# A change to a kernel

A Trainium2 kernel in raw Bass. Each change is traced through the code before it is run; then its result is given, and at the end why.

## The inputs

From the reference program:

~~~python
D_MODEL = 1024
BATCH = 1
SEQ = 256
DEPTH = 4
CHUNK = 64
N_MIXERS = 3
N_RET = (DEPTH + 2) // 3
N_CONV = (DEPTH + 1) // 3
N_SB = DEPTH // 3
RET_HEADS = 4
RET_DK = D_MODEL // RET_HEADS
RET_DV = 2 * D_MODEL // RET_HEADS
ROPE_BASE = 10000.0
CONV_WIDTH = 31
SB_HEADS = 16
SB_DH = D_MODEL // SB_HEADS
SB_BLOCK = 128
D_FF = 4 * D_MODEL
EPS = 1e-6
DEPTH_2 = 2
CONV_WIDTH_2 = D_MODEL
CONV_K = 3
POOL_WIDTH = D_MODEL
POOL_GROUPS = 4
POOL_WINDOWS = (2, 4, 8, 16)
N_HEADS = 16
N_KV_HEADS = 4
HEAD_DIM = D_MODEL // N_HEADS
WINDOW = 128
BLOCK = 128
N_BUCKETS = 32
MAX_DISTANCE = 128
N_BRANCHES = 3
D_FF_2 = -(-8 * D_MODEL // (3 * 256)) * 256
NEG_INF = -1e30
Q_WIDTH = N_HEADS * HEAD_DIM
KV_WIDTH = N_KV_HEADS * HEAD_DIM
IN_SIZES = (CONV_WIDTH_2, CONV_WIDTH_2, CONV_WIDTH_2, POOL_WIDTH, Q_WIDTH, KV_WIDTH, KV_WIDTH,
            D_MODEL, D_MODEL, D_MODEL)
IN_TOTAL = sum(IN_SIZES)
_drawn_inputs = setup_inputs
def setup_inputs(seed=0):
    out = dict(first_inputs(seed))
    for name, value in second_inputs(seed + 1).items():
        if name != "x":
            out[name + "_2"] = value
    return out
def setup_inputs(seed=0):
    import zlib
    import numpy as np
    out = dict(_drawn_inputs(seed))
    spreads = {}
    factors = {'ret_gn_b': 4.958,
     'conv_pw1_b': 7.506,
     'conv_dw_b': 3.756,
     'conv_ln_w': 3.452,
     'conv_ln_b': 7.954,
     'conv_pw2_b': 4.692,
     'sb_q_norm': 8.0,
     'sb_k_norm': 8.0,
     'pool_scale_2': 5.308,
     'attn_sink_2': 8.0,
     'g_ffn_2': 3.052,
     'g_final_2': 8.071,
     'rel_bias_2': 3.796}
    for name, (base, spread) in spreads.items():
        noise = np.random.default_rng([zlib.crc32(name.encode()), seed]).standard_normal(out[name].shape)
        drawn = base * np.exp(spread * noise) if base else spread * noise
        out[name] = __import__('jax').numpy.asarray(drawn.astype(out[name].dtype))
    for name, factor in factors.items():
        out[name] = (out[name] * factor).astype(out[name].dtype)
    return out
~~~

## The kernel

This version passes the check below. Parts that the changes do not touch are left out, as marked.

~~~python
import numpy as np
import concourse.bass as bass
from concourse import mybir
F32 = mybir.dt.float32
F32R = mybir.dt.float32r
ALU = mybir.AluOpType
WITH_SQRT, WITH_EXP_AND_LN, WITH_SILU = 3, 6, 18
ACT = mybir.ActivationFunctionType
AX = mybir.AxisListType
P = 128
D = 1024
SEQ = 256
# ... lines 13 to 16 left out
RET_HEADS, RET_DK, RET_DV, CHUNK = 4, 256, 512, 64
# ... lines 18 to 25 left out
FFN1_CHUNKS = 8
FFN2_CHUNKS = D_FF2 // 256
# ... lines 28 to 31 left out
    at, n = {}, 0
    for name, size in sizes:
        at[name] = n
        n += size
    return at, n
def constant_tables():
# ... lines 38 to 46 left out
    half = RET_DK // 2
    inv = (f(10000.0) ** (-np.arange(half, dtype=f) / f(half))).astype(f)
    ang = (np.arange(SEQ, dtype=f)[:, None] * inv[None, :]).astype(f)
    out["rope"] = np.concatenate(
        [a.reshape(2, P, half).transpose(1, 0, 2).reshape(P, -1) for a in (np.cos(ang), np.sin(ang))],
        axis=1).astype(f)
    before = s < t
# ... lines 54 to 57 left out
    for w in POOL_WINDOWS:
# ... lines 59 to 61 left out
        mats.append(m.reshape(2, P, SEQ).transpose(1, 0, 2).reshape(P, -1))
# ... lines 63 to 77 left out
def lay_out_weights(a):
    out = []
    def unit(*pieces):
        out.extend(piece.reshape(-1) for piece in pieces)
# ... lines 82 to 84 left out
    def cols(w, first, second=None):
        second = first + 256 if second is None else second
        unit(rows_on_partitions(w[:, first:first + 256]), rows_on_partitions(w[:, second:second + 256]))
    def tokens(w, first, second=None):
        second = first + 256 if second is None else second
        w = np.concatenate([w[:, first:first + 256], w[:, second:second + 256]], axis=1)
        unit(rows_on_partitions(w[:D // 2]), rows_on_partitions(w[D // 2:]))
    def rows(w):
# ... lines 93 to 99 left out
    def row_units(w):
        for i in range(0, w.shape[0], 512):
            rows(w[i:i + 512])
    def mlp1(i):
        for kind, t in ffn_order(FFN1_CHUNKS):
            if kind == "A":
                (tokens if t == 0 else cols)(a["ffn_w1"][i], 512 * t)
            else:
                rows(a["ffn_w2"][i][512 * t:512 * t + 512])
    def retention(j):
        w, wo = a["ret_w_in"][j], a["ret_w_out"][j]
        token_units(w[:, :2 * D])
        for h in range(RET_HEADS + 1):
# ... lines 113 to 115 left out
            if h > 0:
                rows(wo[RET_DV * (h - 1):RET_DV * h])
    def hybrid(j):
# ... lines 119 to 141 left out
        for kind, t in ffn_order(FFN2_CHUNKS):
            if kind == "A":
                (tokens if t == 0 else cols)(a["w_gu_2"][j], 256 * t, D_FF2 + 256 * t)
            else:
                rows(a["w_down_2"][j][256 * t:256 * t + 256])
# ... lines 147 to 154 left out
    for half in range(2):
        for part in range(3):
            tokens(w, D * part + 512 * half)
# ... lines 158 to 176 left out
def unit_widths():
    mlp1 = [UNIT] * (2 * FFN1_CHUNKS)
    mlp2 = [UNIT if kind == "A" else UNIT // 2 for kind, _ in ffn_order(FFN2_CHUNKS)]
# ... lines 180 to 182 left out
class Place:
# ... lines 184 to 192 left out
        self.row = 0
        self.it = None
        self.per = {}
# ... lines 196 to 207 left out
    def at(self, value, name, times=1, over=1):
        if self.it is None:
            return value
        return value + self.it * (self.per[name] * times // over)
    def due(self, name, n=1):
        assert self.it is None
# ... lines 214 to 216 left out
    before = S.counts()
    with engine.Fori(0, count) as it:
        S.it, S.per = it, per
        body()
    S.it = None
# ... lines 222 to 224 left out
def mlp_walk(engine, S, chunks, per, first, step, last):
    first()
    step(True)
    loops, rest = divmod(chunks - 2, 2)
    def body():
        step(False)
        step(False)
    repeat(engine, S, loops, per, body)
    if rest:
        step(False)
    last()
def build_program(nc, stream, columns, stacked_taps, u_rows, x_in, rows, tables, rel_bias, bias_rows, scratch, out):
# ... lines 237 to 241 left out
    with ctx:
        def sb(name, shape, dt=F32):
            return ctx.enter_context(nc.sbuf_tensor(name, shape, dt))
        def sem(name):
            return ctx.enter_context(nc.semaphore(name))
# ... lines 247 to 269 left out
        acc = ctx.enter_context(nc.psum_tensor("acc", [P, 2, D], F32))
# ... lines 271 to 274 left out
        piece_used = sem("piece_used")
# ... lines 276 to 294 left out
        last_root = sem("last_root")
        taps_ready = sem("taps_ready")
        taps_in = sem("taps_in")
        stacked = [sem(f"stacked{i}") for i in range(4)]
        u_stored = sem("u_stored")
        summed = sem("summed")
        xs_ready = sem("xs_ready")
        qk_ready = sem("qk_ready")
        scores_ready = sem("scores_ready")
        gated_ready = sem("gated_ready")
        conv_ready = sem("conv_ready")
        added = sem("added")
        conv_gated = sem("conv_gated")
        mean_ready = sem("mean_ready")
        delta_ready = sem("delta_ready")
        centred = sem("centred")
        squared = sem("squared")
        normed = sem("normed")
        softplus_ready = sem("softplus_ready")
        weights_ready = sem("weights_ready")
        max_ready = sem("max_ready")
        exp_ready = sem("exp_ready")
        z_full = sem("z_full")
        z_drained = sem("z_drained")
        turned_full = sem("turned_full")
        turned_drained = sem("turned_drained")
        out_full = sem("out_full")
        out_drained = sem("out_drained")
        opened = sem("opened")
        x_full = sem("x_full")
        x_drained = sem("x_drained")
        y_full = sem("y_full")
        y_drained = sem("y_drained")
        bias_product = sem("bias_product")
        bias_vec = sem("bias_vec")
        vec = sem("vec")
        sca = sem("sca")
        x_in_place = [sem(f"x_in_place{a}") for a in range(2)]
        loaded = sem("loaded")
        cols_in = sem("cols_in")
        first_gain_in = sem("first_gain_in")
        quarter_in = [sem(f"quarter_in{i}") for i in range(2)]
        quarter_hi = sem("quarter_hi")
        quarter_lo = sem("quarter_lo")
        root_primed = sem("root_primed")
        table = sem("table")
        gn_rows = sem("gn_rows")
        bias_in = [sem(f"bias_in{i}") for i in range(2)]
        row_in = sem("row_in")
        three_hi = sem("three_hi")
        three_lo = sem("three_lo")
        zeroed = sem("zeroed")
        warm_in = sem("warm_in")
        stored = sem("stored")
        released = sem("released")
        WARM = hid_both[:, 0, 0, 0:P].bitcast(F32)
        IDLE = acc[:, 1, 512:512 + P]
        block = ctx.enter_context(nc.Block())
        def place_of(u, piece):
            return slice(piece * UNIT // 2, piece * UNIT // 2 + widths[u] // 2)
        def quarter(n):
            return slice(n * UNIT // 4, (n + 1) * UNIT // 4)
        def parts(u, piece, n):
            return [w[u % 2][:, place_of(u, piece)].rearrange("p (k n) -> p k n", n=n) for w in (w_hi, w_lo)]
        def colv(name, i, n=1):
            return cols[:, col_at[name] + i:col_at[name] + i + n]
        def four(s):
            return slice(4 * s, 4 * s + 4)
        def tiles(ap, t=SEQ):
            return ap.rearrange("p (k t) -> p k t", t=t)
        R_Q, R_K = tiles(work[:, 0:2048]), tiles(work[:, 2048:4096])
        R_DECAY = work[:, 4096:5632].rearrange("p (h t) -> p h t", h=RET_HEADS)
        R_COS, R_SIN = (work[:, a:a + 256].rearrange("p (a d) -> p a d", a=2) for a in (5632, 5888))
        R_GAIN = work[:, 6144:6656].rearrange("p (g d) -> p g d", g=2)
        R_V = work[:, 10240:12288].rearrange("p (b a d) -> p b a d", b=2, a=2)
        R_SG = work[:, 8192:10240].rearrange("p (b a d) -> p b a d", b=2, a=2)
        R_S = work[:, 7680:8064]
        R_GN = work[:, 12288:13312].rearrange("p (g d) -> p g d", g=2)
        R_N = work[:, 13312:14336].rearrange("p (a d) -> p a d", a=2)
        R_T = work[:, 14336:15360].rearrange("p (a d) -> p a d", a=2)
        R_ROT = work[:, 6656:7680].rearrange("p (a d) -> p a d", a=2)
        UW = SEQ + SHIFTS * STEPS - 1
        XW = SEQ + SHIFTS * (STEPS - 1)
        C_U = tiles(work[:, 0:KT * UW], UW)
        C_Y, C_SQ = tiles(work[:, 2304:4352]), tiles(work[:, 4352:6400])
        C_NEG, C_DELTA, C_DSQ = (val[:, 1, a:a + SEQ] for a in (256, 512, 768))
        C_GATE = tiles(gate[:].rearrange("p b n -> p (b n)"))
        C_MEAN = work[:, 6400:6528]
        C_M = work[:, 6528:6784]
        C_B = work[:, 6784:7808]
        C_T = tiles(work[:, 8192:8704])
        C_TAPS = work[:, 7808:8000].rearrange("p (n s) -> p n s", n=len(STACKED_TILES))
        C_EYE = work[:, 8064:8096]
        C_STAT = work[:, 10240:16384].rearrange("p (n b s c) -> p n b s c", n=len(STACKED_TILES), b=SHIFTS, s=STEPS)
        C_X = [region[:, SHIFTS * XW * i:SHIFTS * XW * (i + 1)].rearrange("p (b t) -> p b t", b=SHIFTS)
               for region, i in ((hid_both[:].rearrange("p h k t -> p (h k t)").bitcast(F32), 0),
                                 (hid_both[:].rearrange("p h k t -> p (h k t)").bitcast(F32), 1),
                                 (hid_both[:].rearrange("p h k t -> p (h k t)").bitcast(F32), 2),
                                 (val[:].rearrange("p b n -> p (b n)"), 0))]
        S_Q, S_K = (tiles(work[:, a:a + 2048]) for a in (0, 2048))
        S_V = work[:, 4096:6144].rearrange("p (a d) -> p a d", a=2)
        S_MASK = work[:, 6144:6528]
        S_TRI, S_ONES = work[:, 6528:6656], work[:, 6656:6784]
        S_GAIN = work[:, 6784:6912].rearrange("p (g d) -> p g d", g=2)
        S_Z, S_L = (work[:, a:a + 3072].rearrange("p (b h t) -> p b h t", b=4, h=2) for a in (10240, 13312))
        S_X = {name: n for n, name in enumerate(("q0", "k0", "z0", "z1", "z2", "z3", "q1", "k1"))}
        S_Y = {name: n for n, name in enumerate(("s0", "o0", "s1", "o1", "s2", "o2", "s3", "o3"))}
        S_PAIR = {name: n for n, name in enumerate(("z4", "z5", "z6", "s4", "z7", "s5", "o4", "s6", "o5", "s7", "o6", "o7"))}
        H_MERGED = work[:, 0:2048].rearrange("p (i n) -> p i n", i=2)
        H_UP = work[:, 2048:4096].rearrange("p (a d) -> p a d", a=2)
# ... lines 405 to 420 left out
        def wide(n):
            return slice(512 * n, 512 * n + 512)
        B_HOT, B_REL, B_VEC = work[:, 15360:15872], work[:, 8064:8192], work[:, 15872:16384]
        TABLES_BIAS, TABLES_RET, TABLES_CONV, TABLES_SB, TABLES_SINK, TABLES_POOL = 6, (6, 15), 7, 11, (16, 18), (17, 19)
        CONV_FIRST = 16 + 2 * FFN1_CHUNKS
# ... lines 426 to 428 left out
        def _(sp):
            S = Place()
            def load():
# ... lines 432 to 434 left out
                for piece in range(2):
                    rows_n = P * n // D
                    row = S.at(S.row, "row")
                    src = stream[row:row + rows_n, :] if S.it is None else stream[bass.ds(row, rows_n), :]
# ... lines 439 to 450 left out
            def mlp(chunks, width):
                def step(first):
                    load()
                    load()
                mlp_walk(sp, S, chunks, {"u": 4, "row": 2 * P * (UNIT + width) // D}, load, step, load)
# ... lines 456 to 458 left out
            for piece in range(2):
                src = stream[2 * P * piece:2 * P * (piece + 1), :].rearrange("(p a) n -> p a n", a=2)
                sp.dma_start(raw[0][:, quarter(2 * piece)], src[:, 0, :]).then_inc(quarter_in[piece], 16)
                sp.dma_start(raw[0][:, quarter(2 * piece + 1)], src[:, 1, :]).then_inc(arrived[0][piece], 16)
# ... lines 463 to 468 left out
            for mixer_units in (14, 6, 8, 16):
                loads(mixer_units)
                mlp(FFN1_CHUNKS, UNIT)
            for layer in range(2):
# ... lines 473 to 475 left out
                mlp(FFN2_CHUNKS, UNIT // 2)
# ... lines 477 to 483 left out
        def _(pool):
# ... lines 485 to 494 left out
            def gain_row(chunks):
                S.c += chunks
                pool.wait_ge(act_lo_done, S.c - 1)
                fetch(val[:, S.c % 2, :], row_of(rows["gains"][S.due("gains") - 1, :]), gain_in)
# ... lines 499 to 502 left out
            def retention(j):
# ... lines 504 to 508 left out
                fetch(R_GAIN[:, 0, :], row_of(rows["ret_q_norm"][j, :]))
                fetch(R_GAIN[:, 1, :], row_of(rows["ret_k_norm"][j, :]))
                fetch(work[:, 4096:5632], tables["decay"])
                if j:
                    gain_row(FFN1_CHUNKS)
# ... lines 514 to 516 left out
                for h in range(RET_HEADS):
                    if h:
                        region_free()
                    fetch(R_GN[:, 0, :], row_of(rows["ret_gn_w"][j, RET_DV * h:RET_DV * (h + 1)]), gn_rows)
                    fetch(R_GN[:, 1, :], row_of(rows["ret_gn_b"][j, RET_DV * h:RET_DV * (h + 1)]), gn_rows)
# ... lines 522 to 551 left out
            fetch(C_B, row_of(rows["conv_pw2_b"][0, :]))
# ... lines 553 to 556 left out
            for part in range(4):
                hs = slice(4 * part, 4 * part + 4)
# ... lines 559 to 562 left out
            gain_row(FFN1_CHUNKS)
# ... lines 564 to 568 left out
            fetch(S_GAIN[:, 0, :], row_of(rows["sb_q_norm"][0, :]))
            fetch(S_GAIN[:, 1, :], row_of(rows["sb_k_norm"][0, :]))
            zero(S_ONES, 1.0)
            gain_row(FFN1_CHUNKS)
# ... lines 573 to 576 left out
            fetch(ROW, row_of(rows["final_norm"]), row_in)
            pool.wait_ge(stored, 80)
            flat = scratch.rearrange("h t r -> h (t r)")
            for layer in range(2):
                if layer:
                    region_free()
                fetch(work[:, 15880:15912], row_of(rows["sink"][layer, :]))
# ... lines 584 to 592 left out
                gain_row(FFN2_CHUNKS if layer else FFN1_CHUNKS)
# ... lines 594 to 600 left out
            fetch(ROW, row_of(rows["g_final"]), row_in)
        @block.tensor
        def _(pe):
            S = Place()
            mm, tr = nc.tensor.matmul, nc.tensor.transpose
            row_norm_next = [False]
            halves = []
            def open_piece(piece, n):
                pe.wait_ge(lo_done, S.at(2 * S.u + 1 + piece, "u", 2))
                return parts(S.u, piece, n)
            def close(last, pieces=1):
                last.then_inc(piece_used, pieces)
# ... lines 613 to 617 left out
            def open_ring():
# ... lines 619 to 621 left out
                return acc[:, (S.q - 1) % 2, :]
# ... lines 623 to 627 left out
            def three(o, a_hi, a_lo, b_hi, b_lo, start, stop):
                mm(o, a_hi, b_hi, start=start, stop=False)
                mm(o, a_hi, b_lo, start=False, stop=False)
                return mm(o, a_lo, b_hi, start=False, stop=stop)
            def unit_f(a_hi=act_hi, a_lo=act_lo, middle=None, quarters=None):
                o = open_pair()
                for piece in range(2):
                    h, l = open_piece(piece, 2 * P)
                    for n in range(2):
                        if n == 1 and quarters is not None:
                            quarters(piece)
                        b = (2 * piece + n) * SEQ
                        for k in range(KT):
                            last = three(o[:, b:b + SEQ], h[:, k, n * P:(n + 1) * P], l[:, k, n * P:(n + 1) * P],
                                         a_hi[:, k, :], a_lo[:, k, :], k == 0, k == KT - 1)
                    close(last)
                    if piece == 0 and middle is not None:
                        middle()
                S.u += 1
            def unit_both(both=act, quarter=None, middle=None, quarters=None):
                for piece in range(2):
                    o = open_pair()
                    h, l = open_piece(piece, 2 * P)
                    by_bank = quarters is None and (piece == 1 or quarter is None)
                    for k in range(KT if by_bank else 0):
                        for n in range(2):
                            mm(tiles(o[:, 512 * n:512 * n + 512]), h[:, k, n * P:(n + 1) * P], both[:, :, k, :],
                               start=k == 0, stop=False)
                        for n in range(2):
                            last = mm(o[:, 512 * n:512 * n + SEQ], l[:, k, n * P:(n + 1) * P], both[:, 0, k, :],
                                      start=False, stop=k == KT - 1)
                    for n in range(0 if by_bank else 2):
                        if (piece, n) == (0, 1) and quarter is not None:
                            quarter()
                        if n == 1 and quarters is not None:
                            quarters(piece)
                        b, cs = 512 * n, slice(n * P, (n + 1) * P)
                        for k in range(KT):
                            mm(tiles(o[:, b:b + 512]), h[:, k, cs], both[:, :, k, :], start=k == 0, stop=False)
                            last = mm(o[:, b:b + SEQ], l[:, k, cs], both[:, 0, k, :], start=False, stop=k == KT - 1)
                    close(last)
                    if piece == 0 and middle is not None:
                        middle()
                S.u += 1
            def unit_t(middle=None, quarters=None, by_half=False):
                o = open_pair()
                for piece in range(2):
                    h, l = open_piece(piece, 512)
                    for a in range(2):
                        if a == 1 and quarters is not None:
# ... lines 678 to 682 left out
                        if by_half and (piece, a) == (1, 0):
                            last.then_inc(token_half, 1)
                    close(last)
                    if piece == 0 and middle is not None:
                        middle()
                S.u += 1
            def keep_busy(m, n):
                for _ in range(n):
                    mm(IDLE, m, m, start=True, stop=True)
            def turn_half(a, g):
                o = halves[a]
                pe.wait_ge(xs_ready, S.due("xs_ready"))
                for k in range(4 * g, 4 * g + 4):
                    last = tr(o[:, P * k:P * (k + 1)], xs[:, a, P * k:P * (k + 1)], ident[:])
                last.then_inc(norm_turned, 1)
            def first_half():
                halves[:] = [open_pair()]
                turn_half(0, 0)
                turn_half(0, 1)
            def first_unit(mode, turn_at=5, by_half=False):
                halves.append(open_pair())
                if mode == "F":
                    o = [acc[:, a, 0:512] for a in range(2)]
                else:
                    both = open_pair()
                    o = [both[:, 512 * a:512 * (a + 1)] for a in range(2)]
                pieces = []
                for a in range(2):
                    for k in range(KT):
                        if k % 4 == 0:
                            await_chunks(1)
                            if a == 0 and S.u == 0:
                                pe.wait_ge(quarter_lo, k // 4 + 1)
                                pieces.append(parts(0, k // 4, 512))
                            elif a == 0:
                                pieces.append(open_piece(k // 4, 512))
                        if a == 0 and S.u == 0 and k % 4 == 2:
                            pe.wait_ge(lo_done, k // 4 + 1)
                        h, l = pieces[k // 4]
                        last = three(o[a], act_hi[:, k, P * a:P * a + P],
                                     act_lo[:, k, P * a:P * a + P], h[:, k % 4, :], l[:, k % 4, :],
                                     k == 0, k == KT - 1)
                        if by_half and (a, k) == (0, KT - 1):
                            last.then_inc(token_half, 1)
                        if a == 0 and k in (turn_at, turn_at + 1):
                            turn_half(1, k - turn_at)
                close(last, 2)
                S.u += 1
                if mode == "F":
                    halves[:] = [open_pair()]
            def turn_first():
                pe.wait_ge(first_copied, S.due("first_copied"))
                transpose_into(halves[0], xs[:, 0, :].rearrange("p (a d) -> p a d", a=2))
            def unit_r(a_hi, a_lo, at, k_n, first, final, quarter=None, by_half=False, last_tile=None):
                def add(a, n, i, h, l):
# ... lines 738 to 744 stand in the diff
                            if (n, a) == (1, 1) and quarter is not None:
                                quarter()
                            if by_half and n == 0:
                                await_chunks(1)
                            for i in range(k_n):
                                last = add(a, n, i, h, l)
                        close(last)
                else:
                    pieces = []
                    for a in range(2):
                        if by_half:
                            await_chunks(1)
                        for n in range(2):
                            if a == 0:
                                pieces.append(open_piece(n, 512))
                            for i in range(k_n):
                                if (a, n, i) == (0, 0, 3) and last_tile is not None:
                                    last_tile()
                                last = add(a, n, i, *pieces[n])
                                if (a, n, i) == (1, 1, 0) and k_n == 4 and not row_norm_next[0]:
                                    first_half()
                            if (a, n) != (1, 1):
                                last.then_inc(acc_quarter, 1)
                    close(last, 2)
                S.u += 1
                if final and k_n != 4 and not row_norm_next[0]:
                    first_half()
            def transposes(src):
                transpose_into(open_pair(), src)
                return S.p - 1
            def transpose_into(o, src):
                for f in range(4):
                    for a in range(2):
                        last = tr(o[:, f * SEQ + P * a:f * SEQ + P * a + P], src[:, a, f * P:(f + 1) * P], ident[:])
                last.then_inc(pair_full, 1)
            def mul_b(k_n, first, final):
                await_chunks(1)
                unit_r(hid_hi, hid_lo, 4 * ((S.c - 1) % 2), k_n, first, final)
            def mlp1():
                def step(first):
                    unit_both(quarter=turn_first if first else None)
                    mul_b(4, first, False)
                mlp_walk(pe, S, FFN1_CHUNKS, {"u": 4, "p": 4, "c": 2}, lambda: first_unit("F"), step,
                         lambda: mul_b(4, False, True))
            def mlp2():
                def step(first):
                    unit_both(quarter=turn_first if first else None)
                    mul_b(2, first, False)
                mlp_walk(pe, S, FFN2_CHUNKS, {"u": 4, "p": 4, "c": 2}, lambda: first_unit("F"), step,
                         lambda: mul_b(2, False, True))
            def retention(with_bias):
                def turn_gated():
                    pe.wait_ge(gated_ready, S.due("gated_ready"))
                    transposes(R_N)
                uses = []
                for i in range(4):
                    if i == 0:
                        first_unit("T", 3 if with_bias else 5, by_half=True)
                    else:
                        if i == 3 and with_bias:
                            pe.wait_ge(table, 16 * TABLES_BIAS)
                            pe.wait_ge(zeroed, 2)
                            mm(acc[:, 0, 0:512], B_REL, B_HOT, start=True, stop=True).then_inc(bias_product, 1)
                        unit_t(by_half=True)
                        pe.wait_ge(qk_ready, S.due("qk_ready"))
                        uses.append(transposes(R_ROT))
                def last_turn(piece):
                    if piece == 1:
                        pe.wait_ge(qk_ready, S.due("qk_ready"))
                        uses.append(transposes(R_ROT))
                for h in range(RET_HEADS + 1):
                    if h < RET_HEADS:
                        v_use = S.p
                        unit_t(quarters=last_turn if h == 0 else None, by_half=True)
                    if h == 0:
                        for use in uses:
                            await_drained(use)
                    elif h < RET_HEADS:
                        turn_gated()
                    if h < RET_HEADS:
                        o = open_pair()
                        for s in range(2):
                            to, frm = (slice(0, SEQ), slice(0, SEQ)) if s == 0 else (slice(SEQ, SEQ + P), slice(P, SEQ))
                            for f in (2 * h, 2 * h + 1):
                                last = mm(o[:, to], R_K[:, f, s * P:(s + 1) * P], R_Q[:, f, frm],
                                          start=f == 2 * h, stop=f == 2 * h + 1)
                        last.then_inc(pair_full, 1)
                        s_use = S.p - 1
                        unit_t()
                        await_drained(v_use)
                        await_drained(s_use)
                        o = open_pair()
                        mm(o[:, 0:512], R_S[:, 0:P], R_V[:, h % 2, 0, :], start=True, stop=True)
                        mm(o[:, 512:1024], R_S[:, P:2 * P], R_V[:, h % 2, 0, :], start=True, stop=False)
                        mm(o[:, 512:1024], R_S[:, 2 * P:3 * P], R_V[:, h % 2, 1, :], start=False, stop=True
                           ).then_inc(pair_full, 1)
                    if h > 0:
                        await_chunks(1)
                        unit_r(hid_hi, hid_lo, 4 * ((S.c - 1) % 2), 4, h == 1, h == RET_HEADS,
                               quarter=turn_gated if h == RET_HEADS - 1 else None)
            def conformer():
                def convolve(n):
                    pe.wait_ge(taps_ready, n + 1)
                    pe.wait_ge(stacked[n % 4], 16 * SHIFTS * (n // 4 + 1))
                    o = open_pair()
                    for g in range(STEPS):
                        for b in range(SHIFTS):
                            rows_b = slice(P // SHIFTS * b, P // SHIFTS * (b + 1))
                            last = mm(o[rows_b, 0:SEQ], C_STAT[:, n, b, g, :], C_X[n % 4][:, b, SHIFTS * g:SHIFTS * g + SEQ],
# ... lines 854 to 857 left out
                first_unit("F")
# ... lines 859 to 865 left out
                for k in (2, 3):
                    last = mm(o[:, 0:SEQ], C_MEAN, C_Y[:, k, :], start=k == 2, stop=k == 3)
# ... lines 868 to 871 left out
                mm(o[:, 0:SEQ], C_MEAN, C_T[:, 0, :], start=True, stop=False)
                mm(o[:, 512:512 + SEQ], C_MEAN, C_SQ[:, 0, :], start=True, stop=False)
                await_drained(uses[5])
                mm(o[:, 0:SEQ], C_MEAN, C_Y[:, 7, :], start=False, stop=True).then_inc(mean_ready, 1)
                pe.wait_ge(squared, 4)
                mm(o[:, 512:512 + SEQ], C_MEAN, C_SQ[:, 7, :], start=False, stop=True).then_inc(pair_full, 1)
                keep_busy(ident[:], 24)
                for i in range(2):
                    unit_r(act_hi, act_lo, 4 * i, 4, i == 0, i == 1, by_half=True)
            def stick_breaking():
                def open_for(name):
                    if name in S_X:
                        if S_X[name]:
                            pe.wait_ge(x_drained, S_X[name])
                        return acc[:, 0, :], x_full
                    if name in S_Y:
                        if S_Y[name]:
                            pe.wait_ge(y_drained, S_Y[name])
                        return acc[:, 1, :], y_full
                    return open_pair(), pair_full
                def turn(name, i):
# ... lines 893 to 899 left out
                def z(j):
# ... lines 901 to 903 left out
                    for i in range(2):
                        hs = slice(64 * i, 64 * i + 64)
                        mm(o[:, 512 * i:512 * i + SEQ], S_K[hs, j, 0:P], S_Q[hs, j, :], start=True, stop=True)
                    for i in range(2):
                        hs = slice(64 * i, 64 * i + 64)
                        last = mm(o[:, 512 * i + SEQ:512 * i + SEQ + P], S_K[hs, j, P:SEQ], S_Q[hs, j, P:SEQ],
                                  start=True, stop=True)
                    last.then_inc(full, 1)
                def suffix_sums(j):
                    pe.wait_ge(scores_ready, S.due("scores_ready"))
                    o, full = open_for(f"s{j}")
                    for i in range(2):
                        m, b = S_L[:, j % 4, i, :], 512 * i
                        mm(o[:, b:b + SEQ], S_TRI, m[:, 0:SEQ], start=True, stop=False)
                        mm(o[:, b + P:b + SEQ], S_ONES, m[:, SEQ:SEQ + P], start=False, stop=True)
                        last = mm(o[:, b + SEQ:b + SEQ + P], S_TRI, m[:, SEQ:SEQ + P], start=True, stop=True)
                    last.then_inc(full, 1)
                def outputs(j):
# ... lines 922 to 925 left out
                    for s in range(2):
                        for i in range(2):
                            w, vs = S_Z[:, j % 4, i, :], P * j + 64 * i
                            rows_i, cs = slice(64 * i, 64 * i + 64), slice(P * s, SEQ)
                            last = mm(o[rows_i, cs], S_V[:, s, vs:vs + 64], w[:, SEQ * s:SEQ + P * s],
                                      start=s == 0, stop=s == 1)
                    last.then_inc(full, 1)
                def projected(n, a, at=(0, 1, 2, 3)):
                    h, l = pieces[n]
                    for i in at:
                        last = three(acc[:, a, 512 * n:512 * (n + 1)], hid_hi[:, i, P * a:P * a + P],
                                     hid_lo[:, i, P * a:P * a + P], h[:, i, :], l[:, i, :], i == 0, False)
                    return last
                first_unit("T")
                unit_t(quarters=lambda piece: turn("q0", 0) if piece else None)
                unit_t(quarters=lambda piece: turn("k0", 1) if piece else None)
# ... lines 942 to 948 left out
                def second_k(piece):
# ... lines 950 to 952 left out
                    else:
                        turn("q1", 0)
# ... lines 955 to 957 left out
                unit_t(quarters=lambda piece: turn("k1", 1) if piece else outputs(3))
                v_uses.append(S.p - 1)
# ... lines 960 to 964 left out
                pieces = [open_piece(0, 512)]
# ... lines 966 to 968 left out
                close(projected(0, 1))
# ... lines 970 to 972 left out
                pieces.append(open_piece(1, 512))
# ... lines 974 to 980 left out
                close(projected(1, 1, (2, 3)))
# ... lines 982 to 984 left out
            def hybrid(layer):
                base = 8 * layer
                def unit_kv():
                    o = open_pair()
                    for piece in range(2):
                        h, l = open_piece(piece, 2 * P)
                        for n in range(2):
                            b, cs = 512 * piece + SEQ * n, slice(P * n, P * (n + 1))
                            for k in range(KT):
                                if piece == 0:
                                    ops = (h[:, k, cs], l[:, k, cs], act_hi[:, k, :], act_lo[:, k, :])
                                else:
                                    ops = (act_hi[:, k, cs], act_lo[:, k, cs], h[:, k, :], l[:, k, :])
                                last = three(o[:, b:b + SEQ], *ops, k == 0, k == KT - 1)
                        close(last)
                    S.u += 1
                def z(j):
# ... lines 1002 to 1006 left out
                    o = acc[:, 0, :]
                    for a in range(2):
                        for i in range(2):
                            b, hs = 512 * i + SEQ * a, slice(64 * i, 64 * i + 64)
                            last = mm(o[:, b:b + SEQ], H_Q[hs, j, P * a:P * a + P], H_K[hs, j // 4, :],
                                      start=True, stop=True)
                    last.then_inc(z_full, 1)
                def turn(j, outs):
# ... lines 1015 to 1019 left out
                    o = acc[:, 1, :]
# ... lines 1021 to 1026 left out
                def outputs(j, turns):
                    pe.wait_ge(turned_drained, base + turns)
                    pe.wait_ge(out_drained, base + j)
                    o = acc[:, 1, :]
                    for s in range(2):
                        for i in range(2):
                            hs, vs = slice(64 * i, 64 * i + 64), P * (j // 4) + 64 * i
                            last = mm(o[hs, 0:SEQ], H_V[:, s, vs:vs + 64], H_PT[:, j % 2, i, s, :],
# ... lines 1035 to 1041 left out
                def at_quarter(slot):
                    if slot - 1 in HEADS_AT:
                        j = HEADS_AT[slot - 1]
                        turn(j, sum(1 for s in HEADS_AT if s + 3 <= slot))
                first_unit("F")
                unit_both(quarter=turn_first)
# ... lines 1048 to 1062 left out
                for i in range(2):
                    o = open_pair()
                    for k in range(4 * i, 4 * i + 4):
                        b = (k % 4) * SEQ
                        for s, t0, t1, start, stop in ((0, 0, P - reach, True, True), (1, P - reach, SEQ, True, False),
                                                       (0, P - reach, P + reach, False, True)):
                            last = mm(o[:, b + t0:b + t1], H_UP[:, s, k * P:(k + 1) * P],
# ... lines 1070 to 1074 left out
                for i in range(2):
                    o = acc[:, i, :]
                    h, l = open_piece(i, 2 * P)
                    for n in range(4):
                        cs = slice((n % 2) * P, (n % 2 + 1) * P)
                        for k in (n // 2 * 2, n // 2 * 2 + 1):
                            last = three(o[:, n * SEQ:(n + 1) * SEQ], h[:, k, cs], l[:, k, cs],
                                         hid_hi[:, 4 * i + k, :], hid_lo[:, 4 * i + k, :], k % 2 == 0, k % 2 == 1)
                    close(last)
# ... lines 1084 to 1112 left out
        def _(act):
            S = Place()
            run = nc.scalar.activation
            def split_piece(v, piece):
                slot, part = v % 2, place_of(v, piece)
                act.wait_ge(arrived[slot][piece], S.at(16 * (v // 2 + 1), "u", 16, 2))
                if v >= 2:
                    act.wait_ge(piece_used, S.at(2 * (v - 2) + piece + 1, "u", 2))
# ... lines 1121 to 1126 left out
            def next_unit():
                ahead(S.u + 1)
                S.u += 1
                act.wait_ge(piece_used, S.at(2 * S.u, "u", 2))
# ... lines 1131 to 1137 left out
            def copy_first():
                run(xs[:, 0, :].rearrange("p (a d) -> p a d", a=2), acc[:, :, 0:512], ACT.Copy).then_inc(first_copied, 1)
# ... lines 1140 to 1157 left out
            def round_chunk(dst, src=None):
                if src is None:
# ... lines 1160 to 1163 left out
            def hid(k_n=4):
                at = 4 * (S.c % 2)
                return hid_hi[:, at:at + k_n, :]
# ... lines 1167 to 1190 left out
            def norm_first():
                def high(n):
                    act.wait_ge(arrived[0][n // 2] if n % 2 else quarter_in[n // 2], 16)
                    run(w_hi[0][:, quarter(n)], raw[0][:, quarter(n)], ACT.Copy).then_inc(
# ... lines 1195 to 1243 left out
            def piece_done(piece):
                act.wait_ge(piece_used, S.at(2 * S.u + piece + 1, "u", 2))
            def mlp1():
# ... lines 1247 to 1266 left out
                mlp_walk(act, S, FFN1_CHUNKS, {"u": 4, "split": 4, "p": 4, "c": 2, "v": 2}, first_a, make, last_b)
            def last_b():
                S.u += 1
            def mlp2():
# ... lines 1271 to 1295 left out
                mlp_walk(act, S, FFN2_CHUNKS, {"u": 4, "split": 4, "p": 4, "c": 2, "v": 4}, first_a, make, last_b)
            def retention():
# ... lines 1298 to 1304 left out
                def unit_end():
                    S.u += 1
                    act.wait_ge(piece_used, 2 * S.u)
                for i in range(4):
                    ahead(S.u + 1)
                    o, done, slot = use()
                    for a in range(2):
# ... lines 1312 to 1318 left out
                        for g in (2 * a, 2 * a + 1):
                            cs = slice(SEQ * g, SEQ * (g + 1))
                            last = run(gate[:, slot, cs], xs[:, i % 2, cs], ACT.Square, scale=RET_DK ** -0.5,
# ... lines 1322 to 1355 left out
            def conformer():
# ... lines 1357 to 1407 left out
                for i in range(2):
                    for a in range(2):
                        act.wait_ge(normed, S.due("normed"))
                        t = slice(P * a, P * (a + 1))
# ... lines 1412 to 1418 left out
            def stick_breaking():
                def unit_end():
                    S.u += 1
                    act.wait_ge(piece_used, 2 * S.u)
# ... lines 1423 to 1428 left out
                def take_v(half):
                    o, done, slot = unit_end()
                    run(S_V[:, :, 512 * half:512 * (half + 1)], o[:].rearrange("p (a d) -> p a d", a=2),
# ... lines 1432 to 1436 left out
                def turned(name):
                    act.wait_ge(x_full, S_X[name] + 1)
                    o, done = acc[:, 0, :], x_drained
# ... lines 1440 to 1518 left out
            def hybrid(layer):
# ... lines 1520 to 1527 left out
                def turned(j):
# ... lines 1529 to 1531 left out
                    run(H_PT[:, j % 2, :, :, :], acc[:, 1, :].rearrange("p (h a t) -> p h a t", h=2, a=2),
# ... lines 1533 to 1536 left out
                def low_unit(dst, between=None):
                    due = S.split == S.u + 1
                    for piece in range(2):
# ... lines 1540 to 1543 left out
                        if piece == 0 and between is not None:
# ... lines 1545 to 1561 left out
                for slot in range(14):
                    if slot % 2 == 0 and slot:
                        f = slot // 2 - 1
                        S.u += 1
                        act.wait_ge(piece_used, 2 * S.u)
# ... lines 1567 to 1650 left out
        def _(dve):
# ... lines 1652 to 1664 left out
            def next_unit():
                ahead(S.u + 1)
                S.u += 1
                dve.wait_ge(piece_used, S.at(2 * S.u, "u", 2))
# ... lines 1669 to 1690 left out
            def rest_chunk(hi, lo, src=None):
                if src is None:
# ... lines 1693 to 1697 left out
            def rest_hid(at, k_n=4):
                rest_chunk(hid_hi[:, at:at + k_n, :], hid_lo[:, at:at + k_n, :])
# ... lines 1700 to 1714 left out
            def residual(a, n):
                if (a, n) == (1, 1):
                    dve.wait_ge(piece_used, 2 * S.u)
                else:
                    dve.wait_ge(acc_quarter, S.due("acc_quarter"))
                tt(x[:, a, wide(n)], acc[:, a, wide(n)], x[:, a, wide(n)], ALU.add).then_inc(x_ready, 1)
# ... lines 1721 to 1732 left out
            def norm_first():
                def low(a, g):
                    ts_ = slice(P * a, P * (a + 1))
                    rest_chunk(act_hi[:, four(g), ts_], act_lo[:, four(g), ts_], tiles(val[:, g, wide(a)], P))
                def rest(n):
                    dve.wait_ge(hi_done if n % 2 else quarter_hi, n // 2 + 1)
                    tt(w_lo[0][:, quarter(n)], raw[0][:, quarter(n)], w_hi[0][:, quarter(n)].bitcast(F32),
# ... lines 1740 to 1769 left out
            def norm(row=False, short=False):
# ... lines 1771 to 1775 left out
                def lows(a):
                    o, done, _ = use()
                    for g in range(2):
                        ts_ = slice(P * a, P * (a + 1))
# ... lines 1780 to 1821 left out
            def mlp1():
# ... lines 1823 to 1829 left out
                def make(first):
                    at = S.c % 2
                    for piece in range(2):
                        if not first:
                            split_piece(S.u + 1, piece)
                        part = slice(512 * piece, 512 * (piece + 1))
# ... lines 1836 to 1847 left out
                mlp_walk(dve, S, FFN1_CHUNKS, {"u": 4, "split": 4, "p": 4, "c": 2, "v": 2, "g": 4}, first_a, make, last_b)
            def mlp2():
# ... lines 1850 to 1879 left out
                mlp_walk(dve, S, FFN2_CHUNKS, {"u": 4, "split": 4, "p": 4, "c": 2, "v": 4, "g": 6}, first_a, make, last_b)
            def retention(layer):
                def halves(ap, h):
                    return ap.rearrange("p a (g h d) -> p a g h d", g=2, h=2)[:, :, :, h, :]
                def rotate(i, turned_use):
# ... lines 1885 to 1887 left out
                    for g in range(4):
                        a, cs = g // 2, slice(SEQ * (g % 2), SEQ * (g % 2 + 1))
                        last = stt(R_N[:, a, cs], xs[:, i % 2, SEQ * g:SEQ * (g + 1)], rstd[:, g:g + 1], gain,
# ... lines 1891 to 1913 left out
                if layer == 0:
                    dve.wait_ge(bias_product, 1)
                    copy(B_VEC, acc[:, 0, 0:512]).then_inc(bias_vec, 1)
                for h in range(RET_HEADS + 1):
# ... lines 1918 to 1922 left out
                    else:
                        o, done = fetch_pair()
                        half = four(S.c % 2)
                        if h < RET_HEADS:
                            copy(val[:, S.c % 2, :], o[:]).then_inc(done, 1)
                            rest_chunk(hid_hi[:, half, :], hid_lo[:, half, :])
                        else:
                            rest_chunk(hid_hi[:, half, :], hid_lo[:, half, :], tiles(o[:]))
# ... lines 1931 to 1966 left out
                    if h > 0:
                        if h < RET_HEADS - 1:
                            ahead(S.u + 1)
                        elif h < RET_HEADS:
                            split_piece(S.split, 0)
                        S.u += 1
            def conformer(layer):
# ... lines 1974 to 1994 left out
                def gated(i):
# ... lines 1996 to 2002 left out
                    two = slice(2 * i, 2 * i + 2)
# ... lines 2004 to 2047 left out
                def half(i, a):
                    y = C_Y[:, four(i), P * a:P * (a + 1)]
                    t = slice(P * a, P * (a + 1))
# ... lines 2051 to 2056 left out
                def rest(i, a):
                    t = slice(P * a, P * (a + 1))
# ... lines 2059 to 2061 left out
                half(0, 0)
                dve.wait_ge(rstd_ready, S.seen["rstd_ready"])
                nc.vector.memset(small[:, 121:122], 0.0).then_inc(done, 1)
                half(0, 1)
                rest(0, 0)
                half(1, 0)
                rest(0, 1)
                half(1, 1)
# ... lines 2070 to 2075 left out
            def stick_breaking(layer):
                dve.wait_ge(table, 16 * TABLES_SB)
                def banks(name):
                    if name in S_X:
                        dve.wait_ge(x_full, S_X[name] + 1)
                        return acc[:, 0, :], x_drained
                    if name in S_Y:
                        dve.wait_ge(y_full, S_Y[name] + 1)
                        return acc[:, 1, :], y_drained
# ... lines 2085 to 2186 left out
            def hybrid(layer):
# ... lines 2188 to 2206 left out
                def scores(j):
# ... lines 2208 to 2212 left out
                    o = acc[:, 0, :].rearrange("p (h a s) -> p h a s", h=2, a=2)
# ... lines 2214 to 2232 left out
                def outputs(j):
                    dve.wait_ge(out_full, base + j + 1)
                    copy(val[:, S.c % 2, SEQ * (j % 4):SEQ * (j % 4 + 1)], acc[:, 1, 0:SEQ]).then_inc(out_drained, 1)
                def join_unit(dst, behind=None, between=None):
                    due = S.split == S.u + 1
                    for piece in range(2):
                        if due:
                            split_piece(S.u + 1, piece)
                        part = slice(512 * piece, 512 * (piece + 1))
                        join(dst[:, part], dst[:, part])
                        await_drained(S.p - 1)
                        if behind is not None:
                            behind(part)
                        if piece == 0 and between is not None:
# ... lines 2247 to 2252 left out
                def scaled_pool(i, dst):
                    for n in range(4):
                        cs = slice(SEQ * n, SEQ * (n + 1))
                        last = stt(dst[:, cs], acc[:, i, cs], colv(f"pool_scale{layer}", 4 * i + n), H_SIGP[:, i, cs],
# ... lines 2257 to 2316 left out
                for i in range(2):
                    dve.wait_ge(piece_used, 2 * S.u - 1 + i)
# ... lines 2319 to 2381 left out
def kernel(**inputs):
# ... lines 2383 to 2388 left out
        array = np.ascontiguousarray(array)
        arrays[name] = array
        return nc.dram_tensor(name, array.shape, mybir.dt.from_np(array.dtype), kind="ExternalInput").ap()
    order = [h for j in range(8) for h in (8 * (j // 4) + j % 4,) * 2 + (8 * (j // 4) + 4 + j % 4,) * 2]
    rows = {k: given(k, a[k]) for k in ("ret_q_norm", "ret_k_norm", "ret_gn_w", "ret_gn_b", "conv_pw2_b",
                                        "sb_q_norm", "sb_k_norm", "final_norm")}
    rows["gains"] = given("gains", np.stack(
        [a["norm_ffn"][0]] + [a[k][i] for i in (1, 2, 3) for k in ("norm_mix", "norm_ffn")]
        + [a[k][i] for i in range(2) for k in ("g_mix_2", "g_ffn_2")]))
    rows["g_final"] = given("g_final", a["g_final_2"])
    rows["sink"] = given("sink", a["attn_sink_2"][:, order])
# ... lines 2400 to 2404 left out
    build_program(nc, given("weights", lay_out_weights(a)), given("columns", lay_out_columns(a)),
                  given("stacked_taps", lay_out_stacked_taps(a)), u_rows,
                  given("x_in", a["x"][0]), rows, tables, given("rel_bias", a["rel_bias_2"]), bias_rows, scratch,
# ... lines 2408 to 2410 left out
~~~

## The check

Each version is built for the chip and then run in the instruction-level simulator with its race detector on. The run must end, and the outputs must be finite and agree with the reference within bounds. A version can fail by a data race, a semaphore race, a deadlock, NaN or inf, wrong values, a read of memory that it has not written, or a refusal by the build. The simulator fills memory that was never written with NaN and refuses most reads of bytes that still belong to an earlier tile.

## Change 1, to the kernel above

~~~diff
--- before.py
+++ after.py
@@ -738,7 +738,24 @@
                     cs = slice(n * 512, n * 512 + 512)
                     return three(acc[:, a, cs], a_hi[:, at + i, P * a:P * a + P], a_lo[:, at + i, P * a:P * a + P],
                                  h[:, i, :], l[:, i, :], first and i == 0, final and i == k_n - 1)
-                if not final:
+                if not final and not by_half and quarter is None:
+                    pieces = []
+                    for turn in range(2):
+                        for n in range(2):
+                            if turn == 0:
+                                pieces.append(open_piece(n, 512))
+                            h, l = pieces[n]
+                            cs = slice(n * 512, n * 512 + 512)
+                            for i in range(k_n):
+                                for x_, w_ in ((a_hi, h), (a_hi, l), (a_lo, h)):
+                                    for half in range(2):
+                                        a = half ^ turn
+                                        rows = slice(64 * half, 64 * half + 64)
+                                        last = mm(acc[:, a, cs], x_[rows, at + i, P * a:P * a + P], w_[rows, i, :],
+                                                  start=first and turn == 0 and i == 0 and x_ is a_hi and w_ is h, stop=False)
+                            if turn == 1:
+                                close(last)
+                elif not final:
                     for n in range(2):
                         h, l = open_piece(n, 512)
                         for a in range(2):
~~~

### Trace

1. The diff has one hunk, in `unit_r` on the tensor engine.
   - The test `if not final:` becomes `elif not final:` behind a new branch, `not final and not by_half and quarter is None`.
   - The new branch opens both weight pieces, then splits each 128-row product into two 64-row products. `half` picks partitions 0-63 or 64-127, and `a = half ^ turn` picks the token half.
   - It touches `acc` (the four quarters), the two operand halves, `lo_done` through `open_piece`, and `piece_used` through `close`. New local names are `turn`, `half`, `rows`, `cs`, `x_` and `w_`.

2. Which calls take the branch?
   - `mul_b(4, first, False)` and `mul_b(2, first, False)` inside the MLP steps take it.
   - So does retention at h = 1 and h = 2. At h = 3 `quarter=turn_gated` is passed, and h = 4 is final.
   - The conformer passes `by_half=True`. Any call in left-out hybrid lines cannot be classified here.
   - The name `rows` becomes local to `unit_r` only. The nested `add` shown uses `cs`, `at` and `first`, so no printed reader loses the outer `rows`.

3. Are all products present exactly once?
   - For k_n = 4, turn 0, n = 0, i = 0, the six matmuls are (hi,h) rows 0-63 to a=0, (hi,h) rows 64-127 to a=1, then (hi,l) and (lo,h) likewise.
   - Turn 1 sends rows 0-63 to a=1 and rows 64-127 to a=0.
   - Each `acc[:, a, cs]` therefore receives both row halves of three products for i = 0..3, which is 24 matmuls of 64 rows replacing 12 of 128.
   - The stationary slice keeps columns `P * a:P * a + P`, matching its output `a`. The sum is the old one in another order.

4. Does the start flag clear a partial sum?
   - The flag is `first and turn == 0 and i == 0 and x_ is a_hi and w_ is h`. The identity tests compare the tuple's own objects, so only the first pair is flagged.
   - Banks: `acc` is [128, 2, 1024] fp32, 4 KiB per `a`, so (a,n) = (0,0), (0,1), (1,0), (1,1) lie in four separate 2 KiB banks, numbered 0, 1, 2, 3 relative to `acc`.
   - With `first`, turn 0 starts banks 0 and 2 at n = 0 and banks 1 and 3 at n = 1, once each. Turn 1 never starts, so the second row half adds.
   - By the Trainium skill's PSUM page a start clears the written bank's bits, and no bank is cleared twice. With `first` false nothing starts, as before. `stop=False` equals the old value on a non-final unit.

5. Are the 64-row operands legal?
   - They start at partition 0 or 64, and both operands of each matmul use the same `rows`. The output starts at partition 0, with 128 partitions and 512 columns in one bank.
   - The stick-breaking code already multiplies `S_K[hs, j, 0:P]` by `S_Q[hs, j, :]` with 64-row slices. A dtype-specific limit on these slices is stated nowhere in print.

6. Do two row tiles write one bank at the same time?
   - Within one (turn, n), rows 0-63 go to one bank and rows 64-127 to the other. At n = 0, turn 0, these are banks 0 and 2; then n = 1 uses 1 and 3.
   - Turn 1, n = 0 swaps: rows 0-63 to bank 2, rows 64-127 to bank 0. The previous users of banks 0 and 2 lie before the whole n = 1 group, 24 matmuls for k_n = 4 and 12 for k_n = 2.
   - The Trainium skill's PSUM page says that different row tiles may not access a bank at once and that software must see to it. Queue position alone is thus insufficient.
   - The TensorE page says concurrent matmuls complete in program order. The turn-1 matmul on rows 0-63 needs that row group free of the n = 1 matmul before it, whose completion follows all turn-0, n = 0 completions. The same argument holds for rows 64-127.
   - Turn 1, n = 1 returns to banks 1 and 3 with the n = 0 group of turn 1 between. The overlap closes on that order; how strictly the race detector treats row tiles is not printed.

7. Does the late close free or hold weights wrongly?
   - Piece 0 is read in turn 0 and turn 1. Its `close(last)` sits under `turn == 1` after its last matmul, and piece 1 closes next: two increments, in the old order.
   - `last` is the rows 64-127 matmul, and the preceding rows 0-63 matmul completes before it by the same program order. The stick-breaking `z` already relies on one increment after both row tiles.
   - Splitters wait for `2 * (v - 2) + piece + 1`, so neither piece of the unit is overwritten early.

8. Can opening piece 1 before piece 0 is closed deadlock?
   - For unit u, the splits of both pieces need `piece_used` only up to unit u-2.
   - In the MLP, the vector engine's `make` runs `split_piece(S.u + 1, piece)` for both pieces when not first; the chunk remainder is later work.
   - For the first chunk the split is skipped there, so it was due earlier; those lines are left out. In retention, `ahead(S.u + 1)` runs in the `next_unit` of the same head's gate unit.
   - Both splits depend on unit u-2, never on piece 0 of unit u, in every printed line. The final branch already opens both pieces before closing.

9. Does an earlier reader of `acc` now collide?
   - In the MLP, `first_unit("F")` fills banks 0 and 2, and one copy reads both and raises `first_copied`. `turn_first` waits for it inside the first `unit_both`, before `mul_b`.
   - In retention with bias, the copy from bank 0 precedes the remainder of head work in the vector program, and `await_chunks(1)` stands before `unit_r`. Bank 0 is written first in both versions.
   - Readers after the unit wait for the final unit's `acc_quarter` or `piece_used`.

10. Weighing: the sums, flags, close counts and waits hold. The riskiest new access is the turn-1 write by the other row tile into a bank still accumulating from turn 0; the intervening n group plus program-order completion closes it. A stricter bank rule in the detector is the residual risk, so the forecast is a pass with moderate confidence.

Verdict before the run: it passes the check (chance of passing: 64 in 100).

### Result

The version failed with a data race.

~~~text
PsumBankConflict: PSUM bank conflict (core 0): PE WRITE(acc) and the earlier PE WRITE(acc) both use PSUM bank 2, partitions 0-31, and nothing orders them: the earlier instruction is PE instruction #509 and engine PE is only synchronized with PE instructions through #434. PSUM collision: two Tensor Engine matmuls from different row tiles (stationary operands at SBUF partitions 64 and 0, tiling mode 64x128) write the same PSUM bank quadrant (partitions 0-127 and 0-127) without ordering. The PE array runs different row tiles of one tiling mode concurrently; on trn2 this is NRT error 1004 (PSUM_COLLISION) at 4 or more fp32 columns per matmul and silently wrong sums at 1-2 columns.
Prior Instruction I-1766 :  PE Matmult out=[dt.float32@acc_set+1024:[[2048, 128], [1, 512]]] in=[dt.float32r@w_hi0_set+263680:[[4096, 64], [1, 512]], dt.float32r@hid_set+265088:[[4096, 64], [1, 128]]] start_tensor_calc=False stop_tensor_calc=False tile_size=(64, 128) tile_position=(64, 0) 
Current Instruction I-1792 :  PE Matmult out=[dt.float32@acc_set+1024:[[2048, 128], [1, 512]]] in=[dt.float32r@w_hi0_set:[[4096, 64], [1, 512]], dt.float32r@hid_set+128:[[4096, 64], [1, 128]]] start_tensor_calc=False stop_tensor_calc=False tile_size=(64, 128) tile_position=(0, 0) 
~~~

## Trying a fix

The prior write, I-1766, uses rows 64-127 and `acc_set+1024`, the quarter a=1, n=0; the current one, I-1792, writes the same 512 columns from rows 0-63. These are turn 0, half 1 and turn 1, half 0: `a = half ^ turn` sends both row tiles into bank 2. The n=1 group between them is only queue distance, and PE is synchronized through #434, short of #509. Step 6 named this access but closed it by completion order, which does not order row tiles on a bank. A repair that keeps the row tiles in this order needs a completion wait, counted through the MLP loops too, or an explicit drain between the turns. `piece_used` cannot serve, because both pieces are still read in turn 1. A semaphore inside `unit_r` covers the same slip in every caller and keeps the row tiles.

~~~diff
--- before.py
+++ after.py
@@ -274,4 +274,5 @@
         lo_done = sem("lo_done")
         piece_used = sem("piece_used")
+        row_tiles_done = sem("row_tiles_done")
         pair_full = sem("pair_full")
         drained = [sem(f"drained{i}") for i in range(2)]
@@ -605,4 +606,9 @@
             mm, tr = nc.tensor.matmul, nc.tensor.transpose
             row_norm_next = [False]
+            tiled = [0, 0]
+            def tiled_before(first):
+                if first:
+                    tiled[1] = S.u
+                return tiled[0] + (S.u - tiled[1]) // 2
             halves = []
             def open_piece(piece, n):
@@ -734,5 +740,5 @@
                 pe.wait_ge(first_copied, S.due("first_copied"))
                 transpose_into(halves[0], xs[:, 0, :].rearrange("p (a d) -> p a d", a=2))
-            def unit_r(a_hi, a_lo, at, k_n, first, final, quarter=None, by_half=False, last_tile=None):
+            def unit_r(a_hi, a_lo, at, k_n, first, final, quarter=None, by_half=False, last_tile=None, before=None):
                 def add(a, n, i, h, l):
                     cs = slice(n * 512, n * 512 + 512)
@@ -741,5 +747,11 @@
                 if not final and not by_half and quarter is None:
                     pieces = []
+                    if before is None:
+                        before = tiled[0]
+                        tiled[0] += 1
                     for turn in range(2):
+                        if turn == 1:
+                            last.then_inc(row_tiles_done, 1)
+                            pe.wait_ge(row_tiles_done, S.at(before + 1, "u", 1, 2))
                         for n in range(2):
                             if turn == 0:
@@ -795,19 +807,21 @@
                         last = tr(o[:, f * SEQ + P * a:f * SEQ + P * a + P], src[:, a, f * P:(f + 1) * P], ident[:])
                 last.then_inc(pair_full, 1)
-            def mul_b(k_n, first, final):
+            def mul_b(k_n, first, final, before=None):
                 await_chunks(1)
-                unit_r(hid_hi, hid_lo, 4 * ((S.c - 1) % 2), k_n, first, final)
+                unit_r(hid_hi, hid_lo, 4 * ((S.c - 1) % 2), k_n, first, final, before=before)
             def mlp1():
                 def step(first):
                     unit_both(quarter=turn_first if first else None)
-                    mul_b(4, first, False)
+                    mul_b(4, first, False, tiled_before(first))
                 mlp_walk(pe, S, FFN1_CHUNKS, {"u": 4, "p": 4, "c": 2}, lambda: first_unit("F"), step,
                          lambda: mul_b(4, False, True))
+                tiled[0] += FFN1_CHUNKS - 1
             def mlp2():
                 def step(first):
                     unit_both(quarter=turn_first if first else None)
-                    mul_b(2, first, False)
+                    mul_b(2, first, False, tiled_before(first))
                 mlp_walk(pe, S, FFN2_CHUNKS, {"u": 4, "p": 4, "c": 2}, lambda: first_unit("F"), step,
                          lambda: mul_b(2, False, True))
+                tiled[0] += FFN2_CHUNKS - 1
             def retention(with_bias):
                 def turn_gated():
~~~

The last matmul of turn 0 signals, and turn 1 starts only after that count. Each MLP loop pass makes two increments, matching `S.at` with half of `u`'s four; an MLP adds its chunks minus one. Reuse of a bank by the next unit that uses row tiles is ordered by `open_piece`, whose split waited for `piece_used` two units back. The risks are a wrong count, which would stall or race, and whether one signal covers both row tiles. Both look small. Chance of passing: 82 in 100.

The patched version passed the check.

The run confirms that a completion wait between the turns removes the report, that one signal covers both row tiles for the check, and that the counts hold through the loops. The vector engine's split and the end of `repeat`, on which the try's reuse argument and loop counts also rest, are in left-out lines, so for these the passing run is the evidence. The patched version was not run on a chip. The wait cures the fault but orders more than needed: turn 1's n = 0 group also waits for turn 0's n = 1 group, so that overlap across the turns is given up. The row tiles stay.

## Why change 1 failed

The deciding rule is in the message and the Trainium skill's PSUM page: row tiles may not share a bank at once, and software must synchronize them.

Before the change, `add` multiplied full 128-row operands, so `unit_r` had no row tiles, and the order of accumulation within a bank needed no wait. In the new branch, `open_piece(1, 512)` runs in turn 0, between the two reported writes, but its wait on `lo_done` reaches back to earlier units and not to the n = 0 group of turn 0.

Chip harm is unclear. The rule is measured on silicon, but matmuls start and complete in program order and 24 matmuls intervene (12 where `k_n` is 2), so real overlap looks unlikely. The rule still leaves the ordering to software, so the distance is not a safeguard to build on.

The trace in hindsight. Step 6 went wrong. It quoted the rule that software must see to the order, then wrote "The overlap closes on that order". Two printed facts were there to be read against the rule: `open_piece` waits on `lo_done`, which step 8 traced back to unit u-2, and `close(last)` comes only at turn 1. Neither makes the tensor engine wait for turn 0. Step 10 repeated the closure and ranked the right place as a mere residual risk.

Step 7's comparison with stick-breaking `z` holds for the one increment, and the run of the patched version agrees with it. It says nothing of a shared bank, because `o[:, 512 * i:...]` gives each row tile its own bank there. Steps 3, 4 and 8 hold.

To carry over. When matmuls on different row tiles write the same quadrant of one PSUM bank, as when a contraction is split and its parts accumulate there, look for a wait that reaches the completion of one row tile's write before the other row tile writes; queue order and intervening matmuls do not count as that order for the check.
